# A change to a kernel

A Trainium2 kernel in raw Bass for eight cores. Each change is traced through the code before it is run; then its result is given, and at the end why.

## The inputs

From the reference program:

~~~python
D_MODEL = 2048
BATCH = 1
SEQ = 1024
DEPTH = 1
CHUNK = 64
N_MEM = 256
EPS = 1e-6
A_HEADS = 16
A_KV_HEADS = 2
A_HEAD_DIM = 64
WINDOW = 128
WINDOW_CHUNKS = WINDOW // CHUNK
A_WIDTH = A_HEADS * A_HEAD_DIM
B_HEADS = 4
B_HEAD_DIM = 128
B_WIDTH = B_HEADS * B_HEAD_DIM
IDX_HEADS = 4
IDX_DIM = 64
TOPK_MAX = 256
Q_BLOCK = 128
C_HEADS = 4
C_HEAD_DIM = 128
C_WIDTH = C_HEADS * C_HEAD_DIM
MIX_WIDTH = A_WIDTH + B_WIDTH + C_WIDTH
N_BUCKETS = 32
MAX_DISTANCE = 1024
N_BIAS_HEADS = A_HEADS + B_HEADS
SPLIT_SIZES = (A_WIDTH, A_KV_HEADS * A_HEAD_DIM, A_KV_HEADS * A_HEAD_DIM,
               B_WIDTH, B_WIDTH, B_WIDTH,
               IDX_HEADS * IDX_DIM, IDX_DIM, IDX_HEADS,
               C_WIDTH, MIX_WIDTH)
IN_WIDTH = sum(SPLIT_SIZES)
kernel_name = "hybrid_chunk_causal_swa_dsa_memory_block"
_drawn_inputs = setup_inputs
def setup_inputs(seed: int = 0) -> dict:
    key = jax.random.key(seed)
    ks = jax.random.split(key, 10)
    f32 = jnp.float32
    x = jax.random.normal(ks[0], (BATCH, SEQ, D_MODEL), f32)
    mem = jax.random.normal(ks[1], (BATCH, N_MEM, D_MODEL), f32)
    g_norm = 1.0 + 0.01 * jax.random.normal(ks[2], (DEPTH, D_MODEL), f32)
    w_in = jax.random.normal(ks[3], (DEPTH, D_MODEL, IN_WIDTH), f32) * D_MODEL ** -0.5
    sinks = jax.random.normal(ks[4], (DEPTH, A_HEADS), f32)
    rel_bias = 0.5 * jax.random.normal(ks[5], (N_BUCKETS, N_BIAS_HEADS), f32)
    g_mem = 1.0 + 0.01 * jax.random.normal(ks[6], (DEPTH, D_MODEL), f32)
    w_mem_kv = jax.random.normal(ks[7], (DEPTH, D_MODEL, 2 * C_WIDTH), f32) * D_MODEL ** -0.5
    w_out = jax.random.normal(ks[8], (DEPTH, MIX_WIDTH, D_MODEL), f32) * MIX_WIDTH ** -0.5
    g_final = 1.0 + 0.01 * jax.random.normal(ks[9], (D_MODEL,), f32)
    return {"x": x, "mem": mem, "g_norm": g_norm, "w_in": w_in, "sinks": sinks,
            "rel_bias": rel_bias, "g_mem": g_mem, "w_mem_kv": w_mem_kv,
            "w_out": w_out, "g_final": g_final}
def setup_inputs(seed=0):
    import zlib
    import numpy as np
    out = dict(_drawn_inputs(seed))
    spreads = {}
    factors = {'g_norm': 8.0, 'sinks': 8.0, 'g_mem': 8.0, 'g_final': 5.571}
    for name, (base, spread) in spreads.items():
        noise = np.random.default_rng([zlib.crc32(name.encode()), seed]).standard_normal(out[name].shape)
        drawn = base * np.exp(spread * noise) if base else spread * noise
        out[name] = __import__('jax').numpy.asarray(drawn.astype(out[name].dtype))
    for name, factor in factors.items():
        out[name] = (out[name] * factor).astype(out[name].dtype)
    return out
~~~

## The kernel

This version passes the check below. Parts that the changes do not touch are left out, as marked.

~~~python
import math
from contextlib import ExitStack
import concourse.bass as bass
from concourse import mybir
F32 = mybir.dt.float32
F32R = mybir.dt.float32r
BF16 = mybir.dt.bfloat16
ALU = mybir.AluOpType
ACT = mybir.ActivationFunctionType
AX = mybir.AxisListType
P = 128
CORES = 8
SEQ, D = 1024, 2048
KT = D // P
NB = SEQ // P
OWN, PREV = NB - 1, NB - 2
NMEM = 256
EPS = 1e-6
CHUNK = 64
NCHUNK = SEQ // CHUNK
TOPK = 256
ROUNDS = TOPK // 8
NBUCKET, MAXDIST = 32, 1024
AH, BH, CH, IH = 16, 4, 4, 4
A_SCALE = 64 ** -0.5
BC_SCALE = 128 ** -0.5
IDX_SCALE = 64 ** -0.5
IW_SCALE = IH ** -0.5
MASKED = -3.0e38
TAKEN = -3.3e38
BELOW_MASKED = -3.2e38
C_AQ, C_AK, C_AV = 0, 1024, 1152
C_BQ, C_BK, C_BV = 1280, 1792, 2304
C_IQ, C_IK, C_IW = 2816, 3072, 3136
C_CQ, C_GATE = 3140, 3652
IQW = IH * CHUNK + IH
T_BK = 0
T_IQ = T_BK + KT
T_IK = T_IQ + KT // 2
T_AK = T_IK + 1
T_3A = T_AK + KT // 2
STEP = 5
T_3B = T_3A + STEP * KT
T_MK = T_3B + KT
T_MV = T_MK + KT
T_OUT = T_MV + KT
T_OUT2 = T_OUT + KT
T_OUT3 = T_OUT2 + KT // 2
TICKS = T_OUT3 + KT // 2
NRAW, NW, NX = 4, 4, 3
NPIECE = 2 * (NMEM // P)
PIECE = D // 2
WARM = 10
PAIRS = AH // 2
A_L_AT = [T_3B + 1 + 2 * j for j in range(PAIRS)]
A_T_AT = [T_3B + 3 + 2 * j for j in range(PAIRS - 1)] + [T_MK + 2]
A_V_AT = [T_3B + 4 + 2 * j for j in range(PAIRS - 2)] + [T_MK + 1, T_MK + 5]
A_Y_AT = [T_3B + 5 + 2 * j for j in range(PAIRS - 2)] + [T_MK + 3, T_MK + 7]
B_L_AT = [T_MK + 2 + 6 * h for h in range(BH)]
B_T_AT = [[t + 3, t + 4] for t in B_L_AT]
B_V_AT = [t + 6 for t in B_L_AT]
B_Y_AT = [t + 8 for t in B_L_AT]
C_L_AT = [T_MK + 24, T_MK + 26]
C_T_AT = [T_MK + 28, T_MK + 30]
C_V_AT = [T_OUT + 2, T_OUT + 6]
C_Y_AT = [T_OUT + 4, T_OUT + 8]
RSTD_AT = T_IQ + 7
SCORE_AT = [T_AK + 2, T_AK + 3, T_AK + 5, T_AK + 6]
CHOOSE_AT = [T_3A + STEP * s + i for s in range(KT) for i in (0, 1)]
CHOSEN_AT, BIAS_AT = T_3B - 3, T_3B + 9
KZ_AT, KZ_SPLIT_AT = T_3A + 2, T_3B - 2
BK_SPLIT_AT = [T_3B + 8, T_3B + 12, T_MK + 4, T_MK + 13]
BQ_SPLIT_AT = T_3B + 10
BQ_AT, CQ_AT = T_3B + 2, T_MK + 8
MEM_AT = T_3B + 11
TA_AT = [T_3A + STEP * 14 + 3, T_3B + 4, T_3B + 6, T_3B + 8]
MASK_AT = [T_3B - 3, T_3B + 4, T_3B + 6, T_3B + 10]
TB_AT = [T_3B + 5, T_3B + 7, T_3B + 9, T_3B + 10]
GATE_AT = [T_3B - STEP * 4 + 4, T_3B + 2]
SILU_AT = [[T_3B, T_3B + 1, T_3B + 2, T_3B + 3], [T_3B + 4, T_3B + 5, T_3B + 7, T_3B + 8]]
assert len(CHOOSE_AT) == ROUNDS
def light(n):
    s, i = divmod(n - T_3A, STEP)
    return None if i == 0 else divmod(4 * s + i - 1, KT)
def pair_end(p):
    return T_3A + STEP * 4 * (p + 1)
PAIR_COLS = [(C_AQ, C_AQ + 512), (C_BQ, C_CQ), (C_GATE, C_GATE + 512), (C_GATE + 1024, C_GATE + 1536)]
def out_parts(n):
    if n < T_OUT2:
        return [(n - T_OUT, 0, 2), (n - T_OUT, 512, 3)]
    k, c = (2 * (n - T_OUT2), 1024) if n < T_OUT3 else (2 * (n - T_OUT3), 1536)
    return [(k, c, c // 512 - 2), (k + 1, c, c // 512 - 2)]
FINAL = [(0, 512, T_OUT2, 2), (512, 1024, T_OUT2, 3), (1024, 1536, T_OUT3, 0), (1536, 1792, TICKS, 1), (1792, 2048, TICKS, 1)]
EARLY = 3
FINAL_AT = [T_OUT2 + 1, T_OUT2 + 3, T_OUT3 + 1]
def tile_width(n):
    if n < T_IQ:
        return 512
    if n < T_IK:
        return 2 * IQW
    if n == T_IK:
        return KT * CHUNK
    if n < T_3A:
        return 512
    if n < T_3B:
        return 512 if light(n) is None else 1024
    return 512 if n < T_OUT else 1024
def pool_cols(n):
    if T_IQ <= n < T_IK:
        return IQW
    if n == T_IK:
        return KT // 2 * CHUNK
    if n == 0:
        return 192
    if n >= T_OUT:
        return 480
    return 528 if tile_width(n) == 1024 else tile_width(n)
def shared(n):
    return pool_cols(n) < tile_width(n)
SHARED = [0]
for _n in range(TICKS):
    SHARED.append(SHARED[-1] + shared(_n))
EXTRA_AT = [(range(T_IQ, T_IK + 1), 2),
            (range(T_3A + STEP * 3, T_3B - STEP + 1), 1),
            (range(T_3A + STEP * 5, T_3B - STEP + 1), 1),
            (range(T_3A + STEP, T_3A + STEP * 11), 1),
            (range(T_OUT, TICKS), 3),
            (range(T_OUT, TICKS), NRAW)]
NPLACE = NRAW + sum(_count for _, _count in EXTRA_AT)
def raw_places():
    used, times, out = [-1] * NPLACE, [0] * NPLACE, []
    for n in range(TICKS):
        free, base = list(range(NRAW)), NRAW
        for ticks, count in EXTRA_AT:
            if n in ticks:
                free += range(base, base + count)
            base += count
        place = min(free, key=lambda p: used[p])
        times[place] += 1
        out.append((place, None if used[place] < 0 else used[place], times[place]))
        used[place] = n
    return out
RAW_AT, RAW_BEFORE, RAW_COUNT = zip(*raw_places())
PRE_AT = [T_3B + 11, T_3B + 12, T_MK + 5, T_MK + 26, T_MK + 28, T_MK + 30, T_MK + 31]
RES_AT = [T_MK + 8, T_MK + 11, T_MK + 14, T_MK + 17]
TILE_AT = [0]
for _n in range(TICKS):
# ... lines 148 to 150 left out
    def bucket(rel):
        n = abs(rel)
        if n < exact:
            b = n
        else:
            b = min(half - 1, exact + int(math.log(n / exact) / math.log(MAXDIST / exact) * (half - exact)))
        return b + (half if rel > 0 else 0)
# ... lines 158 to 187 left out
        self.w_low = sem("w_low")
        self.w_low_dve = sem("w_low_dve")
# ... lines 190 to 234 left out
        self.tbm_ready = sem("tbm_ready")
# ... lines 236 to 288 left out
def hybrid_layer(nc, xT, x_own, memT, mem_rows, gains, w_stream, sinks, rel_bias_t, g_final, mask_b, mask_a, out):
    ctx = ExitStack()
    with ctx:
        VA_LEN, VB_LEN = 384, 1152
        va_dram = nc.dram_tensor("va_dram", (AH, VA_LEN), F32, kind="Internal").ap()
        vb_dram = nc.dram_tensor("vb_dram", (BH, VB_LEN), F32, kind="Internal").ap()
        ta_dram = nc.dram_tensor("ta_dram", (AH, P, 256), F32, kind="Internal").ap()
        tb_dram = nc.dram_tensor("tb_dram", (BH, P, SEQ), F32, kind="Internal").ap()
        KB = 1024
        end = [(nc.sbuf_base + 127) // 128 * 128]
        def at(name, shape, dt, offset):
            return nc.alloc_sbuf_tensor_at(name, shape, dt, offset=offset)
        def take(nbytes):
            end[0] += nbytes
            return end[0] - nbytes
        HI, LO = take(64 * KB), take(64 * KB)
# ... lines 305 to 308 left out
        TA = at("TA", [P, AH, 256], F32, HI)
        TB = at("TB", [P, BH, SEQ], F32, LO)
        SA = at("SA", [P, 2, 2, 257], F32, LO + 16 * KB)
        PT = at("PT", [P, 2, 512], F32, LO + 16 * KB + 4128)
# ... lines 313 to 317 left out
        SB = at("SB", [P, 2, SEQ], F32, HI1 + 16 * KB)
        PTB = at("PTB", [P, 2, SEQ], F32, HI1 + 24 * KB)
# ... lines 320 to 322 left out
        RAW = take(NRAW * 4 * KB)
        w_raw = at("w_raw", [P, NRAW, 1024], F32, RAW)
        WH, WL = take(NW * 4 * KB), take(NW * 4 * KB)
        w_hi = at("w_hi", [P, NW, 1024], F32R, WH)
        w_lo = at("w_lo", [P, NW, 1024], F32R, WL)
# ... lines 328 to 332 left out
        BK = take(16 * KB)
        bkT = at("bkT", [P, BH, SEQ], F32, BK)
        bk_lo = at("bk_lo", [P, BH, SEQ], F32R, BK)
        VA = at("VA", [AH, VA_LEN], F32, BK)
        VB = at("VB", [BH, VB_LEN], F32, BK + 2 * KB)
# ... lines 338 to 343 left out
        X = take(30 * KB)
# ... lines 345 to 349 left out
        ikw = at("ikw", [P, KT, 2, CHUNK], F32R, X)
# ... lines 351 to 360 left out
        W = at("W", [P, SEQ], F32, X + 4 * KB)
# ... lines 362 to 372 left out
        def small(name, n):
            return at(name, [P, n], F32, take((4 * n + 31) // 32 * 32))
# ... lines 375 to 390 left out
        bank = [ctx.enter_context(nc.psum_tensor(f"bank{i}", [P, 2, 512], F32)) for i in range(4)]
        two = [b[:, :, :].rearrange("p a b -> p (a b)") for b in bank]
        bank = [bank[i // 2][:, i % 2, :] for i in range(8)]
        s = Semaphores(lambda n: ctx.enter_context(nc.semaphore(n)))
# ... lines 395 to 398 left out
        places = [t[:, i, :] for t, count in place_tensors + [(w_raw_out, NRAW)] for i in range(count)]
        def raw_of(n, a, z):
            return places[RAW_AT[n]][:, a:z]
        def chunks(t, n):
            return t.rearrange("p (c k) -> p c k", c=n)
        @block.sync
        def _(sp):
            def tile(n):
                before = RAW_BEFORE[n]
                if before is not None:
                    sp.wait_ge(s.w_low, before + 1)
                    if shared(before):
                        sp.wait_ge(s.w_low_dve, SHARED[before + 1])
                if n == T_IQ:
                    sp.wait_ge(s.sq_done, NPIECE)
                    sp.wait_ge(s.xsq_added, KT - 1)
                if n == EXTRA_AT[3][0].start:
                    sp.wait_ge(s.idx_added, IH)
                if n == EXTRA_AT[1][0].start:
                    sp.wait_ge(s.w_used, T_3A + STEP + 1)
                if n == EXTRA_AT[2][0].start:
                    sp.wait_ge(s.w_used, T_3A + STEP * 3 + 1)
                w = tile_width(n)
                src = w_stream[TILE_AT[n]:TILE_AT[n + 1]].rearrange("(p w) -> p w", p=P)
                sp.dma_start(raw_of(n, 0, w), src).then_inc(s.w_loaded[RAW_AT[n]], 16)
            def x_tile(k):
                if k >= NX:
                    sp.wait_ge(s.x_low, k - NX + 2)
                    sp.wait_ge(s.xsq_done, k - NX + 1)
                sp.dma_start(x_raw[:, k % NX, :], xT[k]).then_inc(s.x_loaded[k % NX], 16)
# ... lines 429 to 453 left out
            for n in range(KT, TICKS):
                if n in TA_AT:
                    if n == TA_AT[0]:
                        sp.wait_ge(s.w_used, T_3A + STEP * KT // 2)
                        sp.wait_ge(s.ta_built, 16)
                        sp.wait_ge(s.tb_built, 16)
                    c = TA_AT.index(n)
                    sp.dma_start(TA[:, 4 * c:4 * c + 4, :], ta_dram[4 * c:4 * c + 4].rearrange("h p k -> p h k"))\
                      .then_inc(s.ta_loaded[c], 16)
                if n in TB_AT:
                    h = TB_AT.index(n)
                    if h == 0:
                        sp.wait_ge(s.w_low, EXTRA_AT[1][0].stop)
                        sp.wait_ge(s.w_low_dve, SHARED[EXTRA_AT[1][0].stop])
                    sp.dma_start(TB[:, h, :], tb_dram[h]).then_inc(s.tb_loaded, 16)
                if n == T_3B + 14:
                    sp.wait_ge(s.w_used, T_3B + KT // 2)
                    for c in range(4):
                        sp.dma_start(memT_raw[:, 4 * c:4 * c + 4, :], memT[c]).then_inc(s.memT_loaded, 16)
                if n in RES_AT:
                    if n == RES_AT[0]:
                        sp.wait_ge(s.a_smax, PAIRS)
                    i = RES_AT.index(n)
                    cols = slice(1024 * (i % 2), 1024 * (i % 2) + 1024)
                    if i < 2:
                        sp.dma_start(h_res[:, cols], x_own[:, cols]).then_inc(s.xres_loaded, 16)
                    else:
                        sp.dma_start(gf_b[:, cols], g_final[:, cols].to_broadcast([P, 1024])).then_inc(s.gf_loaded, 16)
                if n in PRE_AT:
                    i = PRE_AT.index(n)
                    if i == 0:
                        sp.wait_ge(s.kz_low, 2)
# ... lines 486 to 489 left out
                    elif i == 3:
                        sp.wait_ge(s.b_logits, BH)
                    tile(T_OUT + i)
                if not T_OUT <= n < T_OUT + len(PRE_AT):
                    tile(n)
            for i in range(2):
                for first, done in ((0, s.fin_act), (1024, s.fin_dve)):
                    cols = slice(first + 512 * i, first + 512 * i + 512)
                    sp.wait_ge(done, i + 1)
                    sp.dma_start(out[:, cols], out_s[:, cols]).then_inc(s.out_stored, 16)
            sp.wait_ge(s.out_stored, 64)
        @block.gpsimd
        def _(pool):
            pool.memset(ident[:, :], 0.0).then_inc(s.ident_zero, 1)
            pool.wait_ge(s.ident_zero, 1)
            pool.affine_select(out=ident[:, :], in_=ident[:, :], compare_op=ALU.not_equal, fill=1.0, base=0,
                               pattern=[[-1, P]], channel_multiplier=1).then_inc(s.ident_ready, 1)
            pool.memset(ones[:, :], 1.0).then_inc(s.ident_ready, 1)
            def low(n):
                pool.wait_ge(s.w_high, n + 1)
                cols = slice(0, pool_cols(n))
                if n == T_IK:
                    ks = slice(0, cols.stop // CHUNK)
                    dst, hi, raw = ikw[:, ks, 1, :], ikw[:, ks, 0, :], chunks(raw_of(n, 0, KT * CHUNK), KT)[:, ks, :]
                else:
                    dst, hi, raw = w_lo[:, n % NW, cols], w_hi[:, n % NW, cols], raw_of(n, cols.start, cols.stop)
                pool.tensor_tensor(dst, raw, hi.bitcast(F32), ALU.subtract).then_inc(s.w_low, 1)
            for n in range(NW - 1):
                low(n)
            for n in range(TICKS):
                if n + NW - 1 < TICKS:
                    low(n + NW - 1)
                if n == T_IK:
                    pool.wait_ge(s.rb_copied, 3)
                    pool.wait_ge(s.bk_evA, BH)
                    pool.wait_ge(s.bk_evD, BH)
                    for h in range(BH):
                        pool.tensor_tensor(bkT[:, h, :], bkT[:, h, :], rstd_b[:, 0:SEQ], ALU.mult).then_inc(s.bk_scaled, 1)
                if n == T_AK + 1:
                    pool.wait_ge(s.w_used, T_IK + 1)
                    pool.memset(kst[:, :, :, :, :].rearrange("p a b c d -> p (a b c d)"), 0.0).then_inc(s.kst_zero, 1)
                if n == KZ_SPLIT_AT + 1:
                    for g in range(2):
                        pool.wait_ge(s.kz_high, g + 1)
                        pool.tensor_tensor(kz_lo[g], kzT[:, g, :, :, :].rearrange("p e b t -> p (e b t)"), kz_hi[g].bitcast(F32),
                                           ALU.subtract).then_inc(s.kz_low, 1)
                if BIAS_AT <= n < BIAS_AT + BH:
                    h = n - BIAS_AT
                    pool.wait_ge(s.sel_done, 2)
                    pool.wait_ge(s.tb_loaded, 64)
                    pool.tensor_tensor(TB[:, h, :], TB[:, h, :], W[:, :], ALU.add).then_inc(s.tbm_ready, 1)
        @block.scalar
        def _(act):
            def x_high(k):
                act.wait_ge(s.x_loaded[k % NX], 16 * (k // NX) + 16)
                act.activation(hn_hi[:, :, k, :], chunks(x_raw[:, k % NX, :], 2), ACT.Copy, scale=gT[:, k:k + 1])\
                   .then_inc(s.x_high, 1)
            def x_high_half(f):
                act.wait_ge((s.x_loaded0, s.x_loaded[0])[f], 16)
                act.activation(hn_hi[:, f, 0, :], x_raw[:, 0, 512 * f:512 * f + 512], ACT.Copy, scale=gT[:, 0:1]).then_inc(s.x_high, 1)
            def high(n):
                act.wait_ge(s.w_loaded[RAW_AT[n]], 16 * RAW_COUNT[n])
                if n >= NW:
                    act.wait_ge(s.w_used, n - NW + 1)
                w = tile_width(n)
                raw = raw_of(n, 0, w)
                if n == T_IK:
                    act.wait_ge(s.x_low, KT + 1)
                    act.activation(ikw[:, :, 0, :], chunks(raw, KT), ACT.Copy).then_inc(s.w_high, 1)
                else:
                    act.activation(w_hi[:, n % NW, 0:w], raw, ACT.Copy).then_inc(s.w_high, 1)
            def x_square(k):
                if k >= 3:
                    act.wait_ge(s.xsq_added, k - 2)
                dst = xsq_sum[:, :] if k == 0 else xsq[:, k % 2, :]
                act.activation(dst, x_raw[:, k % NX, :], ACT.Square).then_inc(s.xsq_done, 1)
            def piece(i):
                if i >= 1:
                    act.wait_ge(s.sq_done, i)
                act.dma_start(xn_raw[:, :], mem_rows[i // 2, :, PIECE * (i % 2):PIECE * (i % 2) + PIECE]).then_inc(s.xn_loaded, 16)
            def square(i):
                act.wait_ge(s.xn_loaded, 16 * i + 16)
                if i >= 1:
                    act.wait_ge(s.sq_done, i)
                act.activation(sq_junk[:, :], xn_raw[:, :], ACT.Square, accum_out=ssq[:, i:i + 1]).then_inc(s.sq_done, 1)
            def y_high(m):
                act.wait_ge(s.y_turned, m + 1)
                if m == 0:
                    act.wait_ge(s.sg_ready, 4)
                act.activation(yT_hi[m // 8][:, m % 8, :], bank[7][:, 256 + P * (m % 2):256 + P * (m % 2) + P], ACT.Copy)\
                   .then_inc(s.y_high, 1)
            def query_high(i):
                act.wait_ge(s.q_turned, i + 1)
                act.activation(aqT_hi[i], bank[6 + i], ACT.Copy).then_inc(s.aqT_high, 1)
            def square_out(i):
                a, z = FINAL[i][0:2]
                act.wait_ge(s.h_ready, i + 1)
                act.activation(fin_junk[:, a:z], h_res[:, a:z], ACT.Square, accum_out=fssq[:, i:i + 1]).then_inc(s.sq_out, 1)
# ... lines 588 to 597 left out
            for n in range(TICKS):
# ... lines 599 to 616 left out
                if n in (T_IQ - 1, T_IQ):
                    for h in range(BH - 1) if n < T_IQ else (BH - 1,):
                        if h < BH - 1:
                            act.wait_ge(s.bk_done, h + 1)
                        else:
                            act.wait_ge(s.w_used, T_IQ)
                        act.activation(bkT[:, h, 0:512], bank[2 * h], ACT.Copy).then_inc(s.bk_evA, 1)
                if n == RSTD_AT + 1:
# ... lines 625 to 628 left out
                if n == T_IK:
                    act.wait_ge(s.w_used, T_IK)
                    for r in range(2):
                        act.activation(iq_dup[:, :, r, :], chunks(bank[0][:, 0:IH * CHUNK], IH), ACT.Copy, scale=rs[:, 0:1])
                    act.activation(iw[:, :], bank[0][:, IH * CHUNK:IQW], ACT.Copy, scale=rs[:, 1:2]).then_inc(s.iq_ready, 1)
                if n == T_AK:
                    act.wait_ge(s.iq_turned, 1)
# ... lines 636 to 642 left out
                if n == T_3A:
                    act.wait_ge(s.w_used, T_3A)
                    act.wait_ge(s.kst_zero, 1)
                    act.wait_ge(s.bk_scaled, BH)
# ... lines 647 to 652 left out
                if n == KZ_AT + 1:
                    act.wait_ge(s.kz_turned, 1)
                    act.wait_ge(s.idx_added, IH)
                    for b in range(2):
                        last = act.activation(kzT[:, :, :, b, :].rearrange("p g e t -> p (g e) t"), chunks(bank[4 + b], 4), ACT.Copy)
# ... lines 658 to 660 left out
                for p in range(4):
                    if n == pair_end(p):
# ... lines 663 to 669 left out
                        else:
                            g = gsc[:, 1024 * (p - 2):1024 * (p - 1)]
                            act.activation(g, src, ACT.Copy, scale=rstd[:, OWN:OWN + 1]).then_inc(s.own_evac, 1)
                    if p >= 2 and n == GATE_AT[p - 2]:
                        act.wait_ge(s.own_evac, p + 1)
                        if p == 3:
                            act.wait_ge(s.w_used, T_3B + 2)
                        act.activation(etmp[p - 2][:, :], gsc[:, 1024 * (p - 2):1024 * (p - 1)], ACT.Exp, scale=-1.0)\
                           .then_inc(s.gate_exp, 1)
                for half, tick in enumerate((T_3B - STEP + 1, T_MK - 1)):
                    if n == tick:
                        for t in (0, 2):
# ... lines 682 to 684 left out
                if n in MASK_AT:
                    i = MASK_AT.index(n)
                    act.wait_ge(s.ta_loaded[i], 16)
                    act.wait_ge(s.const_loaded, 64)
                    for c in (0, 1, 3):
                        v = TA[:, 4 * i:4 * i + 4, CHUNK * c:CHUNK * c + CHUNK]
                        last = act.activation(v, v, ACT.Identity, bias=maska[:, c:c + 1])
                    last.then_inc(s.ta_masked, 1)
                if n == KZ_SPLIT_AT:
                    act.wait_ge(s.w_low, T_3B)
                    act.wait_ge(s.w_low_dve, SHARED[T_3B])
                    for g in range(2):
                        act.activation(kz_hi[g], kzT[:, g, :, :, :].rearrange("p e b t -> p (e b t)"), ACT.Copy).then_inc(s.kz_high, 1)
                if n == T_3B:
                    query_high(1)
                if n == BQ_AT:
                    act.wait_ge(s.q_turned, 3)
                    act.activation(bqT[:, :, :].rearrange("p a b -> p (a b)"), bank[7], ACT.Copy).then_inc(s.bqT_ready, 1)
                if n in BK_SPLIT_AT:
                    h = BK_SPLIT_AT.index(n)
                    if h >= 2:
                        act.wait_ge(s.a_logits, PAIRS)
                    act.wait_ge(s.bk_scaled, h + 1)
                    act.activation(bk_hi[h], chunks(bkT[:, h, :], 2), ACT.Copy).then_inc(s.bk_high, 1)
                if n == BQ_SPLIT_AT:
                    act.wait_ge(s.a_logits, PAIRS // 2)
                    act.wait_ge(s.bqT_ready, 1)
                    act.activation(bqT_hi, bqT[:, :, :].rearrange("p a b -> p (a b)"), ACT.Copy).then_inc(s.bq_high, 1)
# ... lines 713 to 741 left out
                for c in range(2):
                    if n == C_T_AT[c]:
                        act.wait_ge(s.c_turned, c + 1)
                        act.wait_ge(s.a_out, PAIRS)
                        act.activation(PT[:, c, :], bank[6], ACT.Copy).then_inc(s.c_copied, 1)
                for j in range(PAIRS):
# ... lines 748 to 758 left out
                for c in range(2):
                    if n == C_L_AT[c]:
                        act.wait_ge(s.c_neg, c + 1)
                        act.wait_ge(s.a_turned, PAIRS)
                        for e in range(2):
                            i = AH + BH + 2 * c + e
# ... lines 765 to 772 left out
                if n == T_OUT:
                    for t in range(2):
                        if t == 0:
                            act.wait_ge(s.mv_done, 1)
                        else:
                            act.wait_ge(s.w_used, T_OUT)
                        act.activation(mv[:, t, :], bank[t], ACT.Copy, scale=rstd[:, NB + t:NB + t + 1]).then_inc(s.mv_ready, 1)
            for i in range(EARLY, len(FINAL)):
# ... lines 781 to 789 left out
        def _(dve):
            def carry():
                dve.memset(pace[:, :], 0.0)
            def x_low(k):
                dve.wait_ge(s.x_high, k + 2)
                dve.scalar_tensor_tensor(out=hn_lo[:, :, k, :], in0=chunks(x_raw[:, k % NX, :], 2), scalar=gT[:, k:k + 1],
                                         in1=hn_hi[:, :, k, :].bitcast(F32), op0=ALU.mult, op1=ALU.subtract)\
                   .then_inc(s.x_low, 1)
            def x_low_half(f):
                dve.wait_ge(s.x_high, f + 1)
                dve.scalar_tensor_tensor(out=hn_lo[:, f, 0, :], in0=x_raw[:, 0, 512 * f:512 * f + 512], scalar=gT[:, 0:1],
                                         in1=hn_hi[:, f, 0, :].bitcast(F32), op0=ALU.mult, op1=ALU.subtract).then_inc(s.x_low, 1)
            def refine(r, m, fix, sem, done):
                dve.wait_ge(sem, done + 1)
                dve.tensor_tensor(fix, r, r, ALU.mult).then_inc(sem, 1)
                dve.wait_ge(sem, done + 2)
                carry()
                dve.scalar_tensor_tensor(out=fix, in0=fix, scalar=-0.5, in1=m, op0=ALU.mult, op1=ALU.mult).then_inc(sem, 1)
                dve.wait_ge(sem, done + 3)
                carry()
            def low(n):
                dve.wait_ge(s.w_high, n + 1)
                cols = slice(pool_cols(n), tile_width(n))
                if n == T_IK:
                    ks = slice(cols.start // CHUNK, KT)
                    dst, hi, raw = ikw[:, ks, 1, :], ikw[:, ks, 0, :], chunks(raw_of(n, 0, KT * CHUNK), KT)[:, ks, :]
                else:
                    dst, hi, raw = w_lo[:, n % NW, cols], w_hi[:, n % NW, cols], raw_of(n, cols.start, cols.stop)
                dve.tensor_tensor(dst, raw, hi.bitcast(F32), ALU.subtract).then_inc(s.w_low_dve, 1)
            dve.wait_ge(s.const_loaded, 16)
            def x_add(k):
                dve.wait_ge(s.xsq_done, k + 1)
                if k >= 2:
                    dve.wait_ge(s.xsq_added, k - 1)
                dve.tensor_tensor(xsq_sum[:, :], xsq_sum[:, :], xsq[:, k % 2, :], ALU.add).then_inc(s.xsq_added, 1)
            x_low_half(0)
            low(0)
            x_low_half(1)
            for k in range(1, KT):
                x_low(k)
                if k == 4:
                    dve.wait_ge(s.rb_loaded, 32)
                    dve.memset(VA[:, VA_LEN - 1:VA_LEN], 0.0)
                    dve.memset(VB[:, VB_LEN - 1:VB_LEN], 0.0)
                    for first, last, r in bucket_edges():
                        for V, rb, heads, zero in ((VA, rbA, AH, 255), (VB, rbB, BH, SEQ - 1)):
                            a, z = max(first + zero, 0), last + zero
                            if z > a:
                                ins = dve.tensor_copy(V[:, a:z], rb[:, r:r + 1].to_broadcast([heads, z - a]))
                    ins.then_inc(s.v_built, 1)
# ... lines 840 to 843 left out
            dve.tensor_reduce(ms[:, NB:NB + 2], ssq[:, :].rearrange("p (b i) -> p b i", i=2), AX.X, ALU.add).then_inc(s.ssum_done, 1)
            for n in range(T_IQ, T_IQ + NW - 1):
                low(n)
            for h in range(BH):
                if h < BH - 1:
                    dve.wait_ge(s.bk_done, h + 1)
                else:
                    dve.wait_ge(s.w_used, T_IQ)
                dve.wait_ge(s.va_stored, 16)
                dve.wait_ge(s.vb_stored, 16)
                dve.tensor_copy(bkT[:, h, 512:1024], bank[2 * h + 1]).then_inc(s.bk_evD, 1)
            low(T_IQ + NW - 1)
            dve.wait_ge(s.ssum_done, 1)
            dve.tensor_scalar(ms[:, NB:NB + 2], ms[:, NB:NB + 2], 1.0 / D, EPS, ALU.mult, ALU.add).then_inc(s.ms_done, 1)
            dve.wait_ge(s.x_summed, 1)
            dve.tensor_scalar(ms[:, 0:NB], bank[1][:, 0:NB], 1.0 / D, EPS, ALU.mult, ALU.add).then_inc(s.ms_done, 1)
            low(T_IQ + NW)
            dve.wait_ge(s.rt_done, 1)
            dve.reciprocal(rstd[:, :], rms[:, :]).then_inc(s.rstd_done, 1)
# ... lines 863 to 866 left out
            for i, scale in enumerate((IDX_SCALE, IW_SCALE, BC_SCALE)):
                dve.tensor_scalar(rs[:, i:i + 1], rstd[:, OWN:OWN + 1], scale, None, ALU.mult)
            low(T_IQ + NW + 1)
            low(T_IQ + NW + 2)
            for b in range(NB + 2):
                if b == NB // 2:
                    low(T_IQ + NW + 3)
                last = dve.tensor_copy(rstd_w[:, b, :], rstd[:, b:b + 1].to_broadcast([P, P]))
            last.then_inc(s.rstd_wide, 1)
            low(T_IK)
            dve.wait_ge(s.w_used, T_IK + 1)
            dve.wait_ge(s.rb_copied, 3)
            for i in range(2):
                last = dve.tensor_tensor(ikT[:, 512 * i:512 * i + 512], bank[6 + i], rstd_b[:, 512 * i:512 * i + 512], ALU.mult)
            last.then_inc(s.ikT_ready, 1)
            dve.wait_ge(s.iq_ready, 1)
            for h in range(IH):
                if h == IH - 1:
                    for n in range(T_3A, T_3A + NW - 1):
                        if shared(n):
                            low(n)
                dve.wait_ge(s.relu_ready, h + 1)
                if h == 0:
                    dve.tensor_scalar(W[:, :], relu_s[:, 0, :], iw[:, 0:1], 0.0, ALU.mult, ALU.add).then_inc(s.idx_added, 1)
                else:
                    dve.wait_ge(s.idx_added, h)
                    dve.scalar_tensor_tensor(out=W[:, :], in0=relu_s[:, h % 2, :], scalar=iw[:, h:h + 1], in1=W[:, :],
                                             op0=ALU.mult, op1=ALU.add).then_inc(s.idx_added, 1)
            barred = maskb[:, :].rearrange("p (c o) -> p c o", o=1).to_broadcast([P, NCHUNK, CHUNK])
            dve.wait_ge(s.const_loaded, 64)
            dve.wait_ge(s.idx_added, IH)
            dve.tensor_tensor(chunks(W[:, :], NCHUNK), chunks(W[:, :], NCHUNK), barred, ALU.add).then_inc(s.w_masked, 1)
            def choose(i):
                if i == 0:
                    dve.wait_ge(s.w_masked, 1)
                else:
                    dve.wait_ge(s.top_out, i)
                carry()
                dve.max(top8[:, :], W[:, :]).then_inc(s.top_max, 1)
                dve.wait_ge(s.top_max, i + 1)
                carry()
                dve.match_replace(W[:, :], top8[:, :], W[:, :], TAKEN).then_inc(s.top_out, 1)
            def chosen():
                dve.wait_ge(s.top_out, ROUNDS)
                dve.tensor_scalar(W[:, :], W[:, :], BELOW_MASKED, MASKED, ALU.is_gt, ALU.mult).then_inc(s.sel_done, 1)
                dve.wait_ge(s.sel_done, 1)
                dve.tensor_tensor(chunks(W[:, :], NCHUNK), chunks(W[:, :], NCHUNK), barred, ALU.min).then_inc(s.sel_done, 1)
            def negated(i, n, ready, count, done):
                dve.wait_ge(ready, count)
                dve.tensor_scalar(neg[:, i:i + n], mx[:, i:i + n], -1.0, None, ALU.mult).then_inc(done, 1)
            def y_low(m, highs):
                dve.wait_ge(s.y_high, highs)
                dve.tensor_tensor(yT_lo[m // 8][:, m % 8, :], bank[7][:, 256 + P * (m % 2):256 + P * (m % 2) + P],
                                  yT_hi[m // 8][:, m % 8, :].bitcast(F32), ALU.subtract).then_inc(s.y_low, 1)
            def gated(m, cols, src, i, last):
                ins = dve.scalar_tensor_tensor(out=y[:, m % 2, cols], in0=src, scalar=rec[:, i:i + 1],
                                               in1=gsc[:, P * m + cols.start:P * m + cols.stop], op0=ALU.mult, op1=ALU.mult)
                if last:
                    ins.then_inc(s.y_done, 1)
            def y_free(m):
                if m >= 2:
                    dve.wait_ge(s.y_turned, m - 1)
            def residual(i):
                a, z, ready, b = FINAL[i]
                dve.wait_ge(s.w_used, ready)
                dve.wait_ge(s.xres_loaded, 32)
                dve.tensor_tensor(h_res[:, a:z], bank[b][:, a % 512:a % 512 + z - a], h_res[:, a:z], ALU.add).then_inc(s.h_ready, 1)
            for n in range(T_3A, TICKS):
                if n in CHOOSE_AT[0::2]:
                    choose(CHOOSE_AT.index(n))
                if n + NW - 1 < TICKS and shared(n + NW - 1):
                    low(n + NW - 1)
                if n in CHOOSE_AT[1::2]:
                    choose(CHOOSE_AT.index(n))
                if n == CHOSEN_AT:
                    chosen()
                for half, tick in enumerate((T_3B - STEP + 1, T_MK - 1)):
                    if n == tick:
                        for t in (1, 3):
                            if t == 1:
                                dve.wait_ge(s.bv_done, 3 * half + 2)
                            else:
                                dve.wait_ge(s.w_used, T_MK if half else n)
                            dve.tensor_scalar(bv[:, 4 * half + t, :], bank[t], rstd[:, 4 * half + t:4 * half + t + 1], None,
                                              ALU.mult).then_inc(s.bv_evD, 1)
                if n == T_3B:
                    for i in range(2):
                        dve.wait_ge(s.aqT_high, i + 1)
                        dve.tensor_tensor(aqT_lo[i], bank[6 + i], aqT_hi[i].bitcast(F32), ALU.subtract).then_inc(s.aqT_low, 1)
                if n == CQ_AT:
                    dve.wait_ge(s.cq_turned, 1)
# ... lines 958 to 1028 left out
                for h in range(BH):
                    if n == B_L_AT[h]:
                        i = AH + h
                        if h >= 2:
                            dve.wait_ge(s.b_turned, 2 * h - 2)
                        dve.wait_ge(s.tbm_ready, h + 1)
                        dve.wait_ge(s.b_logits, h + 1)
                        dve.tensor_tensor_reduce(SB[:, h % 2, :], two[2], TB[:, h, :], 1.0, MASKED, ALU.add, ALU.max, mx[:, i:i + 1])\
                           .then_inc(s.b_smax, 1)
                        negated(i, 1, s.b_smax, h + 1, s.b_neg)
                for c in range(2):
                    if n == C_L_AT[c]:
                        i = AH + BH + 2 * c
                        dve.wait_ge(s.c_logits, c + 1)
                        dve.tensor_reduce(mx[:, i:i + 2], chunks(bank[4 + c], 2), AX.X, ALU.max).then_inc(s.c_smax, 1)
                        negated(i, 2, s.c_smax, c + 1, s.c_neg)
                for i in range(EARLY):
# ... lines 1046 to 1096 left out
        def _(pe):
            def three(dsts, hi, lo, rhs_hi, rhs_lo, start, stop):
                for d, r in zip(dsts, rhs_hi):
                    pe.matmul(d, hi, r, start=start, stop=False)
                for d, r in zip(dsts, rhs_lo):
                    pe.matmul(d, hi, r, start=False, stop=False)
                for d, r in zip(dsts, rhs_hi):
                    last = pe.matmul(d, lo, r, start=False, stop=stop)
                return last
            def keys(n):
                k = n - T_BK
                hi, lo = w_hi[:, n % NW, :], w_lo[:, n % NW, :]
                for fs in ((0,), (1,)) if k == 0 else ((0, 1),):
                    pe.wait_ge(s.x_low, 1 if fs == (0,) else k + 2)
                    for h in range(BH):
                        cols = slice(P * h, P * h + P)
                        last = three([bank[2 * h + f] for f in fs], hi[:, cols], lo[:, cols],
                                     [hn_hi[:, f, k, :] for f in fs], [hn_lo[:, f, k, :] for f in fs], k == 0, k == KT - 1)
                        if k == KT - 1 and h < BH - 1:
                            last.then_inc(s.bk_done, 1)
                return last
            def index_queries(n):
                for i in range(2):
                    k, cols = 2 * (n - T_IQ) + i, slice(IQW * i, IQW * i + IQW)
                    last = three([bank[0][:, 0:IQW]], own_hi[k], own_lo[k], [w_hi[:, n % NW, cols]], [w_lo[:, n % NW, cols]],
                                 k == 0, k == KT - 1)
                return last
            def index_keys():
                for k in range(KT):
                    w = ikw[:, k, :, :].rearrange("p a b -> p (a b)")
                    for part, t in enumerate((hn_hi, hn_lo)):
                        for f in range(2):
                            last = pe.matmul(bank[6 + f], w, t[:, f, k, :], start=k == 0 and part == 0, stop=k == KT - 1 and part == 1)
                return last
            def window_keys(n):
                for i in range(2):
                    k, cols = 2 * (n - T_AK) + i, slice(256 * i, 256 * i + 256)
                    for b, (hi, lo) in enumerate(((prev_hi, prev_lo), (own_hi, own_lo))):
                        last = three([bank[4 + b][:, 0:256]], hi[k], lo[k], [w_hi[:, n % NW, cols]], [w_lo[:, n % NW, cols]],
                                     k == 0, k == KT - 1)
                return last
            def values(n, half, k):
                for t in range(4):
                    cols = slice(P * t, P * t + P)
                    if k == 0 and half == 1:
                        pe.wait_ge((s.bv_evA, s.bv_evD)[t % 2], t // 2 + 1)
                    last = three([bank[t]], hn_hi[:, half, k, cols], hn_lo[:, half, k, cols],
                                 [w_hi[:, n % NW, 0:512]], [w_lo[:, n % NW, 0:512]], k == 0, k == KT - 1)
                    if k == KT - 1 and t < 3:
                        last.then_inc(s.bv_done, 1)
                return last
            def own_pair(n, p, k):
                if k == 0:
                    if p == 0:
                        pe.wait_ge(s.relu_ready, IH)
                    elif p == 1:
                        pe.wait_ge(s.kz_ready, 1)
                    else:
                        pe.wait_ge(s.own_evac, p - 1)
                b = 6 - 2 * (p % 2)
                return three([bank[b], bank[b + 1]], own_hi[k], own_lo[k],
                             [w_hi[:, n % NW, 512 * i:512 * i + 512] for i in range(2)],
                             [w_lo[:, n % NW, 512 * i:512 * i + 512] for i in range(2)], k == 0, k == KT - 1)
# ... lines 1160 to 1172 left out
            def memory_values(n):
                k = n - T_MV
                for t in range(2):
                    if k == 0:
                        pe.wait_ge(s.mk_ready, t + 1)
                    cols = slice(P * t, P * t + P)
                    last = three([bank[t]], memT_hi[:, k, cols], memT_lo[:, k, cols], [w_hi[:, n % NW, 0:512]],
                                 [w_lo[:, n % NW, 0:512]], k == 0, k == KT - 1)
                    if k == KT - 1 and t == 0:
                        last.then_inc(s.mv_done, 1)
                return last
            def output(n):
                if n == T_OUT:
                    pe.wait_ge(s.mk_ready, CH)
                elif n == T_OUT2:
                    pe.wait_ge(s.mv_ready, 2)
                for i, (m, _, b) in enumerate(out_parts(n)):
                    pe.wait_ge(s.y_low, m + 1)
                    cols = slice(512 * i, 512 * i + 512)
                    last = three([bank[b]], yT_hi[m // 8][:, m % 8, :], yT_lo[m // 8][:, m % 8, :],
                                 [w_hi[:, n % NW, cols]], [w_lo[:, n % NW, cols]], m == 0, m == KT - 1)
                return last
            def turn(dst, srcs, done):
                for i, src in enumerate(srcs):
                    last = pe.transpose(dst[:, P * i:P * i + P], src, ident[:, :])
                last.then_inc(done, 1)
            def y_turn(m, count=1):
                pe.wait_ge(s.y_done, m + count)
                for i in range(m, m + count):
                    last = pe.transpose(bank[7][:, 256 + P * (i % 2):384 + P * (i % 2)], y[:, i % 2, :], ident[:, :])
                last.then_inc(s.y_turned, count)
            def attention(n):
# ... lines 1205 to 1232 left out
                for h in range(BH):
                    if n == B_V_AT[h]:
                        pe.wait_ge(s.b_copied, h + 1)
                        pe.wait_ge(s.b_copied2, h + 1)
                        pe.wait_ge(s.y_low, PAIRS + h)
                        if h == 0:
                            pe.wait_ge(s.bv_evA, 4)
# ... lines 1240 to 1265 left out
                for h in range(BH):
                    for i in range(2):
                        if n == B_T_AT[h][i]:
                            if i == 0:
                                pe.wait_ge(s.b_probs, h + 1)
                                if h == 0:
                                    pe.wait_ge(s.a_copied, PAIRS)
                                else:
                                    pe.wait_ge(s.b_copied2, h)
# ... lines 1275 to 1301 left out
                for h in range(BH):
                    if n == B_L_AT[h]:
                        if h == 0:
                            pe.wait_ge(s.a_smax, PAIRS)
                        else:
                            pe.wait_ge(s.b_smax, h)
# ... lines 1308 to 1325 left out
            for n in range(TICKS):
                if n == T_IQ:
                    pe.wait_ge(s.bk_evA, 1)
                if n == T_IK:
                    pe.wait_ge(s.bk_evA, BH)
                    pe.wait_ge(s.bk_evD, BH)
                if n == T_AK:
                    pe.wait_ge(s.iq_ready, 1)
                    turn(bank[1], [iq_dup[:, h, :, :].rearrange("p a b -> p (a b)") for h in range(IH)], s.iq_turned)
                    pe.wait_ge(s.rb_copied, 3)
                if n == T_3A:
                    pe.wait_ge(s.iqT_ready, 1)
                    pe.wait_ge(s.relu_ready, 3)
                attention(n)
                pe.wait_ge(s.w_low, n + 1)
                if shared(n):
                    pe.wait_ge(s.w_low_dve, SHARED[n + 1])
                if n < T_IQ:
                    last = keys(n)
                elif n < T_IK:
                    last = index_queries(n)
                elif n == T_IK:
                    last = index_keys()
                elif n < T_3A:
                    last = window_keys(n)
                elif n < T_3B:
                    last = own_pair(n, *light(n)) if light(n) else values(n, 0, (n - T_3A) // STEP)
                elif n < T_MK:
                    last = values(n, 1, n - T_3B)
                elif n < T_MV:
                    last = memory_keys(n)
                elif n < T_OUT:
                    last = memory_values(n)
                else:
                    last = output(n)
                last.then_inc(s.w_used, 1)
                if n == T_IQ:
                    pe.wait_ge(s.xsq_added, KT - 1)
                    pe.wait_ge(s.bk_evD, 1)
# ... lines 1365 to 1425 left out
def masks(core):
    import numpy as np
    b = np.zeros((P, NCHUNK), np.float32)
    b[:, 0:2 * (NB - 1 - core)] = MASKED
    b[0:CHUNK, NCHUNK - 1] = MASKED
    a = np.zeros((P, 4), np.float32)
    a[0:CHUNK, 3] = MASKED
    a[CHUNK:P, 0] = MASKED
    if core == 0:
        a[:, 0:2] = MASKED
    return b, a
def build_program(nc):
    def given(name, shape):
        return nc.dram_tensor(name, shape, F32, kind="ExternalInput").ap()
# ... lines 1440 to 1450 left out
    out = nc.dram_tensor("out_rows", (P, D), F32, kind="ExternalOutput").ap()
# ... lines 1452 to 1479 left out
~~~

## The check

Each version is built for the chip and then run in the instruction-level simulator with its race detector on. The run must end, and the outputs must be finite and agree with the reference within bounds. A version can fail by a data race, a semaphore race, a deadlock, NaN or inf, wrong values, a read of memory that it has not written, or a refusal by the build. The simulator fills memory that was never written with NaN and refuses most reads of bytes that still belong to an earlier tile.

## Change 1, to the kernel above

~~~diff
--- before.py
+++ after.py
@@ -66,7 +66,7 @@
 C_Y_AT = [T_OUT + 4, T_OUT + 8]
 RSTD_AT = T_IQ + 7
 SCORE_AT = [T_AK + 2, T_AK + 3, T_AK + 5, T_AK + 6]
-CHOOSE_AT = [T_3A + STEP * s + i for s in range(KT) for i in (0, 1)]
+CHOOSE_AT = [T_3A + STEP * s + i for s in range(KT) for i in (0, 3)]
 CHOSEN_AT, BIAS_AT = T_3B - 3, T_3B + 9
 KZ_AT, KZ_SPLIT_AT = T_3A + 2, T_3B - 2
 BK_SPLIT_AT = [T_3B + 8, T_3B + 12, T_MK + 4, T_MK + 13]
@@ -105,21 +105,12 @@
     if n < T_3B:
         return 512 if light(n) is None else 1024
     return 512 if n < T_OUT else 1024
-def pool_cols(n):
-    if T_IQ <= n < T_IK:
-        return IQW
-    if n == T_IK:
-        return KT // 2 * CHUNK
-    if n == 0:
-        return 192
-    if n >= T_OUT:
-        return 480
-    return 528 if tile_width(n) == 1024 else tile_width(n)
-def shared(n):
-    return pool_cols(n) < tile_width(n)
-SHARED = [0]
+def by_pool(n):
+    return n - NW + 1 in CHOOSE_AT
+POOL_LOWS, DVE_LOWS = [0], [0]
 for _n in range(TICKS):
-    SHARED.append(SHARED[-1] + shared(_n))
+    POOL_LOWS.append(POOL_LOWS[-1] + by_pool(_n))
+    DVE_LOWS.append(DVE_LOWS[-1] + (not by_pool(_n)))
 EXTRA_AT = [(range(T_IQ, T_IK + 1), 2),
             (range(T_3A + STEP * 3, T_3B - STEP + 1), 1),
             (range(T_3A + STEP * 5, T_3B - STEP + 1), 1),
@@ -406,9 +397,10 @@
             def tile(n):
                 before = RAW_BEFORE[n]
                 if before is not None:
-                    sp.wait_ge(s.w_low, before + 1)
-                    if shared(before):
-                        sp.wait_ge(s.w_low_dve, SHARED[before + 1])
+                    if by_pool(before):
+                        sp.wait_ge(s.w_low, POOL_LOWS[before + 1])
+                    else:
+                        sp.wait_ge(s.w_low_dve, DVE_LOWS[before + 1])
                 if n == T_IQ:
                     sp.wait_ge(s.sq_done, NPIECE)
                     sp.wait_ge(s.xsq_added, KT - 1)
@@ -463,8 +455,8 @@
                 if n in TB_AT:
                     h = TB_AT.index(n)
                     if h == 0:
-                        sp.wait_ge(s.w_low, EXTRA_AT[1][0].stop)
-                        sp.wait_ge(s.w_low_dve, SHARED[EXTRA_AT[1][0].stop])
+                        sp.wait_ge(s.w_low, POOL_LOWS[EXTRA_AT[1][0].stop])
+                        sp.wait_ge(s.w_low_dve, DVE_LOWS[EXTRA_AT[1][0].stop])
                     sp.dma_start(TB[:, h, :], tb_dram[h]).then_inc(s.tb_loaded, 16)
                 if n == T_3B + 14:
                     sp.wait_ge(s.w_used, T_3B + KT // 2)
@@ -507,17 +499,12 @@
             pool.memset(ones[:, :], 1.0).then_inc(s.ident_ready, 1)
             def low(n):
                 pool.wait_ge(s.w_high, n + 1)
-                cols = slice(0, pool_cols(n))
-                if n == T_IK:
-                    ks = slice(0, cols.stop // CHUNK)
-                    dst, hi, raw = ikw[:, ks, 1, :], ikw[:, ks, 0, :], chunks(raw_of(n, 0, KT * CHUNK), KT)[:, ks, :]
-                else:
-                    dst, hi, raw = w_lo[:, n % NW, cols], w_hi[:, n % NW, cols], raw_of(n, cols.start, cols.stop)
-                pool.tensor_tensor(dst, raw, hi.bitcast(F32), ALU.subtract).then_inc(s.w_low, 1)
-            for n in range(NW - 1):
-                low(n)
+                pool.wait_ge(s.w_low_dve, DVE_LOWS[n])
+                w = tile_width(n)
+                pool.tensor_tensor(w_lo[:, n % NW, 0:w], raw_of(n, 0, w), w_hi[:, n % NW, 0:w].bitcast(F32), ALU.subtract)\
+                    .then_inc(s.w_low, 1)
             for n in range(TICKS):
-                if n + NW - 1 < TICKS:
+                if n + NW - 1 < TICKS and by_pool(n + NW - 1):
                     low(n + NW - 1)
                 if n == T_IK:
                     pool.wait_ge(s.rb_copied, 3)
@@ -691,8 +678,8 @@
                         last = act.activation(v, v, ACT.Identity, bias=maska[:, c:c + 1])
                     last.then_inc(s.ta_masked, 1)
                 if n == KZ_SPLIT_AT:
-                    act.wait_ge(s.w_low, T_3B)
-                    act.wait_ge(s.w_low_dve, SHARED[T_3B])
+                    act.wait_ge(s.w_low, POOL_LOWS[T_3B])
+                    act.wait_ge(s.w_low_dve, DVE_LOWS[T_3B])
                     for g in range(2):
                         act.activation(kz_hi[g], kzT[:, g, :, :, :].rearrange("p e b t -> p (e b t)"), ACT.Copy).then_inc(s.kz_high, 1)
                 if n == T_3B:
@@ -809,12 +796,11 @@
                 carry()
             def low(n):
                 dve.wait_ge(s.w_high, n + 1)
-                cols = slice(pool_cols(n), tile_width(n))
+                w = tile_width(n)
                 if n == T_IK:
-                    ks = slice(cols.start // CHUNK, KT)
-                    dst, hi, raw = ikw[:, ks, 1, :], ikw[:, ks, 0, :], chunks(raw_of(n, 0, KT * CHUNK), KT)[:, ks, :]
+                    dst, hi, raw = ikw[:, :, 1, :], ikw[:, :, 0, :], chunks(raw_of(n, 0, w), KT)
                 else:
-                    dst, hi, raw = w_lo[:, n % NW, cols], w_hi[:, n % NW, cols], raw_of(n, cols.start, cols.stop)
+                    dst, hi, raw = w_lo[:, n % NW, 0:w], w_hi[:, n % NW, 0:w], raw_of(n, 0, w)
                 dve.tensor_tensor(dst, raw, hi.bitcast(F32), ALU.subtract).then_inc(s.w_low_dve, 1)
             dve.wait_ge(s.const_loaded, 16)
             def x_add(k):
@@ -827,6 +813,7 @@
             x_low_half(1)
             for k in range(1, KT):
                 x_low(k)
+                low(k)
                 if k == 4:
                     dve.wait_ge(s.rb_loaded, 32)
                     dve.memset(VA[:, VA_LEN - 1:VA_LEN], 0.0)
@@ -873,7 +860,8 @@
                     low(T_IQ + NW + 3)
                 last = dve.tensor_copy(rstd_w[:, b, :], rstd[:, b:b + 1].to_broadcast([P, P]))
             last.then_inc(s.rstd_wide, 1)
-            low(T_IK)
+            for n in range(T_IK, T_IK + NW):
+                low(n)
             dve.wait_ge(s.w_used, T_IK + 1)
             dve.wait_ge(s.rb_copied, 3)
             for i in range(2):
@@ -881,10 +869,8 @@
             last.then_inc(s.ikT_ready, 1)
             dve.wait_ge(s.iq_ready, 1)
             for h in range(IH):
-                if h == IH - 1:
-                    for n in range(T_3A, T_3A + NW - 1):
-                        if shared(n):
-                            low(n)
+                for n in range(T_IK + NW + 2 * h, T_IK + NW + 2 * h + 2):
+                    low(n)
                 dve.wait_ge(s.relu_ready, h + 1)
                 if h == 0:
                     dve.tensor_scalar(W[:, :], relu_s[:, 0, :], iw[:, 0:1], 0.0, ALU.mult, ALU.add).then_inc(s.idx_added, 1)
@@ -932,12 +918,10 @@
                 dve.wait_ge(s.xres_loaded, 32)
                 dve.tensor_tensor(h_res[:, a:z], bank[b][:, a % 512:a % 512 + z - a], h_res[:, a:z], ALU.add).then_inc(s.h_ready, 1)
             for n in range(T_3A, TICKS):
-                if n in CHOOSE_AT[0::2]:
+                if n in CHOOSE_AT:
                     choose(CHOOSE_AT.index(n))
-                if n + NW - 1 < TICKS and shared(n + NW - 1):
+                if n + NW - 1 < TICKS and not by_pool(n + NW - 1):
                     low(n + NW - 1)
-                if n in CHOOSE_AT[1::2]:
-                    choose(CHOOSE_AT.index(n))
                 if n == CHOSEN_AT:
                     chosen()
                 for half, tick in enumerate((T_3B - STEP + 1, T_MK - 1)):
@@ -1337,9 +1321,10 @@
                     pe.wait_ge(s.iqT_ready, 1)
                     pe.wait_ge(s.relu_ready, 3)
                 attention(n)
-                pe.wait_ge(s.w_low, n + 1)
-                if shared(n):
-                    pe.wait_ge(s.w_low_dve, SHARED[n + 1])
+                if by_pool(n):
+                    pe.wait_ge(s.w_low, POOL_LOWS[n + 1])
+                else:
+                    pe.wait_ge(s.w_low_dve, DVE_LOWS[n + 1])
                 if n < T_IQ:
                     last = keys(n)
                 elif n < T_IK:
~~~

### Trace

Step 1. Inventory, in the diff's order.
- `CHOOSE_AT`: offsets (0, 1) become (0, 3), which are DVE ticks for the top-k rounds on `W`/`top8`.
- `pool_cols`/`shared`/`SHARED` go; `by_pool`, `POOL_LOWS`, `DVE_LOWS` arrive. Each weight tile's low half is made by one engine.
- SP `tile`: the wait before reuse of a raw place now uses one of two counters. The SP wait before the `TB` load uses both new counts.
- Pool `low`: full width, with an added wait on `w_low_dve`. The prologue is removed and the loop filtered by `by_pool`.
- ACT `KZ_SPLIT_AT`: new counts.
- DVE `low`: full width, with `ikw` in one piece.
- DVE: `low(k)` in the x loop, 24..27 at `T_IK`, two per index head, and a new filter in the main loop with one `choose` site.
- PE: one counter per tile.

Step 2. Constants. KT = 16, so T_IQ = 16, T_IK = 24, T_AK = 25, T_3A = 33, T_3B = 33 + 80 = 113, T_MK = 129, T_OUT = 161, TICKS = 193. `CHOOSE_AT` is 33, 36, 38, 41, ..., 108, 111: 32 entries, so `assert len(CHOOSE_AT) == ROUNDS` holds. `by_pool(n)` is true for 36, 39, 41, 44, ..., 111, 114.

Step 3. Is every low half made exactly once? DVE before the main loop: 0; 1..15 in the x loop; 16, 17, 18; 19 (`T_IQ + NW - 1`); 20; 21; 22; 23; then `range(T_IK, T_IK + NW)` = 24..27; then for h = 0..3 the pairs 28/29, 30/31, 32/33, 34/35. The main loop starts at n = 33 with tile 36, a Pool tile, then 37 and 38 on DVE, 39 on Pool. The last is n = 189, tile 192. Pool's loop makes 36 first at n = 33 and 114 last at n = 111. The cover is complete and in ascending order on each engine.

Step 4. Do the counters name the right tile? `POOL_LOWS[37]` = 1, and Pool's first increment is tile 36. `DVE_LOWS[36]` = 36, reached after tiles 0..35. PE at tile 36 waits `w_low` >= 1, and at tile 37 `w_low_dve` >= 37, which is tile 37's own increment. Each semaphore has one incrementing engine whose queue is strict FIFO, so the counts are unambiguous.

Step 5. Is a `w_lo` slot overwritten early? Tile n writes slot n % 4 after `w_high` >= n+1, and ACT's `high(n)` waits `w_used` >= n-3, so tile n-4 has been consumed. Pool's extra wait for tile 36 needs only DVE tiles 0..35. The slot reuse is ordered.

Step 6. Can the early DVE lows block the index phase? At h = 0, tiles 28 and 29 need `w_used` 25 and 26, and PE tile 25 needs earlier lows, `iq_ready` and `rb_copied` 3, and DVE has itself waited for the last two by then. At h = 3, tile 35 needs `w_used` 32, which is PE tile 31. The printed PE waits on `iqT_ready` and `relu_ready` 3 come at tick 33. The score matmuls lie in left-out lines, and the position of ACT's `high` call is left out too. Nothing printed closes a cycle here.

Step 7. Do the top-k rounds still finish before their consumer? The main loop runs
`if n in CHOOSE_AT: choose(CHOOSE_AT.index(n))`
and later in the same body
`if n == CHOSEN_AT: chosen()`.
`CHOSEN_AT` is untouched: `T_3B - 3` = 110. Before the change the rounds ran at 33+5s and 34+5s, the last at 109, below 110. Now:
- n = 33: choose(0), `top_out` becomes 1.
- n = 36: choose(1), `top_out` becomes 2.
- n = 73 (s = 8): choose(16), `top_out` becomes 17.
- n = 106 (s = 14, offset 3): choose(29), `top_out` becomes 30.
- n = 108 (s = 15, offset 0): choose(30), `top_out` becomes 31.
- n = 110: not in `CHOOSE_AT`; `low(113)` runs, then `chosen()`.
- n = 111: choose(31) would bring `top_out` to 32.

Step 8. What does `chosen()` wait for? `dve.wait_ge(s.top_out, ROUNDS)` has ROUNDS = 256 // 8 = 32. The only printed increment of `top_out` is the `match_replace` in `choose`, once per round. At tick 110 it stands at 31. The 32nd increment belongs to an instruction behind this wait in the same DVE stream, and the wait holds that stream. Could another engine supply it? `top_out` is not incremented in any printed Pool, ACT, PE or SP line, and the rounds live only in `choose`. DVE stops for ever.

Step 9. What follows from the stop? Lows through tile 113 exist. Pool's `low(114)` needs `DVE_LOWS[114]`, which is met. Tile 115 is a DVE tile due at n = 112 and never comes, so PE stalls at tile 115 at the latest. `sel_done` is never raised, so Pool's bias additions wait as well. The stores to `out` need `fin_act`/`fin_dve` and never start.

Step 10. Remaining places. Pool's removed lows also took away implicit ordering: SP's wait on `w_low` for tile 132 used to place the `h_res` load behind Pool's reads of `W` in the bias additions, and now DVE's counter does not. The address of `h_res` and some SP waits are left out, so this remains open. It lies after tick 110 in any case. Operands are legal: Pool and DVE touch only SBUF in `low`. `ikw` low is written in full by DVE before PE tile 24.

Step 11. Weighing. The top-k wait is certain on every schedule and depends only on printed constants and program order. The lost ordering around `W` is only possible and would arise beyond the point where DVE stops. The forecast is a hang at DVE tick 110, with `top_out` at 31 against a wait for 32.

Verdict before the run: it deadlocks (chance of passing: 2 in 100).

### Result

The version deadlocked.

~~~text
DeadlockException: Deadlock detected!
simulate(): machine quiescent with 21 timeline(s) still parked — deadlock:
  core 0 I-1241: parked on SemWait { wait: SyncWait { sync_type: semaphore, id: 175, ant_name: Some("a_neg"), wait_mode: sem_ge_imm, wait_value: Some(1), wait_reg: None }, receive_overhead_ns: 8 }
  core 0 I-2218: parked on SemWait { wait: SyncWait { sync_type: semaphore, id: 140, ant_name: Some("top_out"), wait_mode: sem_ge_imm, wait_value: Some(32), wait_reg: None }, receive_overhead_ns: 7 }
[cut]
~~~

## Trying a fix

Steps 7 and 8 found it: the parked `top_out` wait for 32 is `chosen()` at tick 110, one tick before `choose(31)`. `CHOSEN_AT` must become 111, keeping the new rounds. Step 10's lost ordering before the `h_res` load needs an SP wait on all four `tbm_ready` counts.

~~~diff
--- before.py
+++ after.py
@@ -68,5 +68,5 @@
 SCORE_AT = [T_AK + 2, T_AK + 3, T_AK + 5, T_AK + 6]
 CHOOSE_AT = [T_3A + STEP * s + i for s in range(KT) for i in (0, 3)]
-CHOSEN_AT, BIAS_AT = T_3B - 3, T_3B + 9
+CHOSEN_AT, BIAS_AT = T_3B - 2, T_3B + 9
 KZ_AT, KZ_SPLIT_AT = T_3A + 2, T_3B - 2
 BK_SPLIT_AT = [T_3B + 8, T_3B + 12, T_MK + 4, T_MK + 13]
@@ -466,4 +466,5 @@
                     if n == RES_AT[0]:
                         sp.wait_ge(s.a_smax, PAIRS)
+                        sp.wait_ge(s.tbm_ready, BH)
                     i = RES_AT.index(n)
                     cols = slice(1024 * (i % 2), 1024 * (i % 2) + 1024)
~~~

At DVE tick 111 `choose(31)` now stands before `chosen()`, so `top_out` reaches 32 and `sel_done` follows before Pool's additions at 122. The new SP wait at 137 needs only `sel_done` 2 and the `TB` loads issued by 123, so it should close no cycle. The remaining risk is another ordering that the old Pool counts supplied through left-out overlays, which the deadlock would have hidden. Chance of passing: 82 in 100.

The patched version passed the check.

The run confirms that `chosen()` at tick 111 ends the deadlock; the patched version was not run on a chip. That the `h_res` load "needs an SP wait" guesses at left-out addresses, and no run tested that hunk alone. It gives up any overlap of that load and SP's later loads with Pool's additions. It "needs only" `sel_done` and the `TB` loads is false: Pool first passes `low(114)` and the `kz_high` waits.

## Why change 1 failed

The deciding rule comes from the code: one engine's stream cannot pass a wait whose only producer follows it. Before the change the last round stood at tick 109, one tick ahead of `chosen()`, and that spacing alone protected the wait; no semaphore did. A chip would hang too, since the sequencer handles the stream in order and the wait can never be met (not run).

The trace in hindsight. The forecast was right, for the right cause, and steps 7 and 8 decided it.

Step 6 rested partly on left-out lines and the unseen `high` call; the runs got past the index phase, which settles that it does not block. Step 10 left open whether the `h_res` load may meet Pool's reads of `W`, with the address left out, and the failing run stops before that place. In the patched version SP waits for all four `tbm_ready` counts at tick 137, before that load and before `tile(137)`. Through `w_loaded` and `w_high`, the vector engine's `low(137)`, issued at its tick 134, and all that follows it there also come after Pool's four additions.

The race detector reported nothing on the patched version. With the addresses left out, this does not show whether the failing version has a race beyond tick 110, nor whether the added wait was needed.

To carry over. When the ticks of a producer's rounds are respaced in a hand-scheduled stream, recompute the last round's tick and compare it with the tick of every same-engine wait for the full count, such as `CHOSEN_AT` against the last entry of `CHOOSE_AT`. Where the two ticks are equal, as in the patch, the order of the calls in the loop body decides.
